# A change to a kernel

A Trainium2 kernel in raw Bass. Each change is traced through the code before it is run; then its result is given, and at the end why.

## The inputs

From the reference program:

~~~python
D_MODEL = 1024
BATCH = 1
SEQ = 1024
DEPTH = 2
DEC_BATCH = 8
DEC_SEQ = 4
PAST_LEN = 512
PAGE_SIZE = 128
N_MIXERS = 2
N_A_LAYERS = (DEPTH + 1) // 2
N_B_LAYERS = DEPTH // 2
N_HEADS = 8
HEAD_DIM = D_MODEL // N_HEADS
N_KV_HEADS = 2
GROUP = N_HEADS // N_KV_HEADS
IDX_HEADS = 8
IDX_DIM = 64
TOPK_MAX = 256
Q_BLOCK = 128
POOL_WINDOWS = (2, 4, 8, 16)
N_POOL_GROUPS = len(POOL_WINDOWS)
POOL_GROUP_DIM = D_MODEL // N_POOL_GROUPS
POOL_STATE = max(POOL_WINDOWS) - 1
D_FF = 4 * D_MODEL
RMS_EPS = 1e-6
Q_W = N_HEADS * HEAD_DIM
KV_W = N_KV_HEADS * HEAD_DIM
QI_W = IDX_HEADS * IDX_DIM
PROJ_SPLITS = (Q_W, Q_W + KV_W, Q_W + 2 * KV_W, Q_W + 2 * KV_W + QI_W, Q_W + 2 * KV_W + QI_W + IDX_DIM)
D_PROJ = Q_W + 2 * KV_W + QI_W + IDX_DIM + IDX_HEADS
kernel_name = 'dsa_pool_hybrid_step'
_drawn_inputs = setup_inputs
def setup_inputs(seed: int = 0) -> dict:
    key = jax.random.key(seed)
    ks = jax.random.split(key, 24)
    f32 = jnp.float32
    n_pages = PAST_LEN // PAGE_SIZE
    n_used = DEC_BATCH * n_pages
    n_pool = n_used + n_used // 4
    def nrm(k, shape, s):
        return jax.random.normal(k, shape, f32) * s
    page_table = jax.random.permutation(ks[6], n_pool)[:n_used].reshape(DEC_BATCH, n_pages).astype(jnp.int32)
    return {
        'x_prompt': nrm(ks[0], (BATCH, SEQ, D_MODEL), 1.0),
        'x_sample': nrm(ks[1], (DEC_BATCH, DEC_SEQ, D_MODEL), 1.0),
        'cache_k': nrm(ks[2], (N_A_LAYERS, n_pool, PAGE_SIZE, N_KV_HEADS, HEAD_DIM), 1.0),
        'cache_v': nrm(ks[3], (N_A_LAYERS, n_pool, PAGE_SIZE, N_KV_HEADS, HEAD_DIM), 1.0),
        'cache_kidx': nrm(ks[4], (N_A_LAYERS, n_pool, PAGE_SIZE, IDX_DIM), 1.0),
        'state_pool': nrm(ks[5], (N_B_LAYERS, DEC_BATCH, POOL_STATE, D_MODEL), 1.0),
        'page_table': page_table,
        'c_prompt': nrm(ks[7], (BATCH, D_MODEL), 1.0),
        'c_sample': nrm(ks[8], (DEC_BATCH, D_MODEL), 1.0),
        'norm_mix_g': 1.0 + nrm(ks[9], (DEPTH, D_MODEL), 0.05),
        'norm_ffn_g': 1.0 + nrm(ks[10], (DEPTH, D_MODEL), 0.05),
        'w_mod': nrm(ks[11], (DEPTH, D_MODEL, 6 * D_MODEL), 0.5 * D_MODEL ** -0.5),
        'b_mod': nrm(ks[12], (DEPTH, 6 * D_MODEL), 0.02),
        'dsa_w_in': nrm(ks[13], (N_A_LAYERS, D_MODEL, D_PROJ), D_MODEL ** -0.5),
        'dsa_w_o': nrm(ks[14], (N_A_LAYERS, N_HEADS * HEAD_DIM, D_MODEL), (N_HEADS * HEAD_DIM) ** -0.5),
        'pool_w': nrm(ks[15], (N_B_LAYERS, N_POOL_GROUPS, POOL_GROUP_DIM, POOL_GROUP_DIM), POOL_GROUP_DIM ** -0.5),
        'pool_scale': 1.0 + nrm(ks[16], (N_B_LAYERS, D_MODEL), 0.1),
        'w_up': nrm(ks[17], (DEPTH, D_MODEL, D_FF), D_MODEL ** -0.5),
        'w_down': nrm(ks[18], (DEPTH, D_FF, D_MODEL), D_FF ** -0.5),
        'final_norm_g': 1.0 + nrm(ks[19], (D_MODEL,), 0.05),
    }
def setup_inputs(seed=0):
    import zlib
    import numpy as np
    out = dict(_drawn_inputs(seed))
    spreads = {}
    factors = {}
    for name, (base, spread) in spreads.items():
        noise = np.random.default_rng([zlib.crc32(name.encode()), seed]).standard_normal(out[name].shape)
        drawn = base * np.exp(spread * noise) if base else spread * noise
        out[name] = __import__('jax').numpy.asarray(drawn.astype(out[name].dtype))
    for name, factor in factors.items():
        out[name] = (out[name] * factor).astype(out[name].dtype)
    return out
~~~

## The kernel

This version passes the check below. Parts that the changes do not touch are left out, as marked.

~~~python
from contextlib import ExitStack
import numpy as np
import concourse.bass as bass
from concourse import mybir
ALU = mybir.AluOpType
ACT = mybir.ActivationFunctionType
F32 = mybir.dt.float32
F32R = mybir.dt.float32r
I32 = mybir.dt.int32
D = 1024
SEQ = 1024
NB = 8
DT = 4
# ... lines 14 to 16 left out
HEADS = 8
# ... lines 18 to 22 left out
TOPK = 256
PS = 15
QW, KW, IW = HEADS * HD, KV * HD, IH * ID
EPS = 1e-6
P = 128
KT8 = D // P
NS = NB * DT
ROWS = SEQ + NS
NC = 3
CW = ROWS // NC
LASTP = SEQ - 2 * CW
TILES = SEQ // P
NVEC = 6 * KT8
UNIT = KT8 * P
SL = PAST + DT
SAMPLE_K = min(TOPK, SL // 4)
# ... lines 39 to 44 left out
TILE_OF = [6, 4, 5, None, 7, 2, 3]
COL_OF = {t: c for c, t in enumerate(TILE_OF)}
LATE, EARLY = slice(0, 4), slice(4, 7)
LATE_V, LATE_A, EARLY_A, EARLY_V = [0, 1], [2, 3], [4, 5], 6
SIGNED = slice(2, 6)
S_COL = COL_OF[None]
BITS = 31
SR = 4
AHEAD = 3
FB = 8
# ... lines 55 to 61 stand in the diff
G_O = G_IN + 3 * N_IN
G_MLP0 = G_O + 24
G_POOL = G_MLP0 + 24 * FB
G_MLP1 = G_POOL + 24
C_ID, C_CM, C_ONE, C_EH, C_SEL, C_RB, C_CMS, C_INV = 0, 128, 256, 260, 388, 452, 708, 712
C_K = C_INV + 64
C_1 = C_K + 35
C_FOLD = C_1 + P
C_ALL = C_FOLD + 9
MG = 4
MGW = P // MG
def constants():
# ... lines 74 to 91 left out
    ks = np.array([SAMPLE_K if t is None else TOPK for t in TILE_OF])
# ... lines 93 to 96 left out
def hybrid_step(nc, x_prompt, x_sample, cache_k, cache_v, cache_kidx, state_pool, page_table, c_prompt, c_sample,
# ... lines 98 to 100 left out
    with ctx:
        top = [(nc.sbuf_base + 63) // 64 * 64]
        def at(name, shape, dt, offset):
            assert offset + 4 * int(np.prod(shape[1:])) <= nc.sbuf_usable_end, name
            return nc.alloc_sbuf_tensor_at(name, shape, dt, offset=offset)
        def sb(name, shape, dt=F32):
# ... lines 107 to 116 left out
        cst = sb("cst", [P, C_ALL])
        mod = sb("mod", [P, 2, NVEC, 9])
# ... lines 119 to 131 left out
        hhi = sb("hhi", [P, KT8, ROWS], F32R)
        hlo = sb("hlo", [P, KT8, ROWS], F32R)
# ... lines 134 to 158 left out
        nv, nr, ny, nz = (put(name, [P, TILES + 1]) for name in ("nv", "nr", "ny", "nz"))
        diag = put("diag", [P, TILES + 1, P])
        tt = put("tt", [P, 4, CW])
        ts = put("ts", [P, KT8, NS])
# ... lines 163 to 227 left out
        def bank(i):
            return pair[i // 2][:, i % 2, :]
        def wide(i):
            return pair[i][:, :, :].rearrange("p a b -> p (a b)")
        ident = cst[:, C_ID:C_ID + P]
# ... lines 233 to 250 left out
        up_ready, up_empty = sem("up_ready"), sem("up_empty")
        down_ready, down_empty = sem("down_ready"), sem("down_empty")
        square_done, hid_square, hid_ready = sem("square_done"), sem("hid_square"), sem("hid_ready")
        sqx_ready, acc_done = sem("sqx_ready"), sem("acc_done")
        acc_first, sq_ready, sq_used = sem("acc_first"), sem("sq_ready"), sem("sq_used")
        stat_mm, nr_ready, ny_ready, diag_ready, root_mm = (sem(n) for n in (
            "stat_mm", "nr_ready", "ny_ready", "diag_ready", "root_mm"))
        t_ready, hh_ready, hs_done, hf_ready = sem("t_ready"), sem("hh_ready"), sem("hs_done"), sem("hf_ready")
        vchain, pchain = sem("vchain"), sem("pchain")
# ... lines 260 to 283 left out
        split_hi, vlo, gated, lo_done = sem("split_hi"), sem("vlo"), sem("gated"), sem("lo_done")
# ... lines 285 to 295 left out
        def chain(eng, ins, key, signal):
            eng.wait_ge(signal, signalled(ins, key, signal))
# ... lines 298 to 307 left out
        MOD_LIST = ([(0, m) for m in range(M_FIRST)] + [(1, m) for m in range(MOD_STEPS)]
                    + [(0, m) for m in range(M_FIRST, MOD_STEPS)])
        def load_mod_step(sp, n, dst, signal):
            layer, m = MOD_LIST[n]
            sp.dma_start(dst, w_mod[layer, :, m * 256:(m + 1) * 256].rearrange(
                "(k p) c -> p k c", p=P)).then_inc(signal, 16)
        M_INDEX, M_SELECT = 8, 30
# ... lines 315 to 321 left out
        def mod_product(pe, out, weights, ks=range(KT8)):
# ... lines 323 to 333 left out
        def mod_bias(dve, n, src):
            layer, m = MOD_LIST[n]
            dve.wait_ge(mod_t, n + 1)
            dve.tensor_tensor(mod[:, layer, 2 * m:2 * m + 2, :], src[:, 0:18].rearrange("p (a b) -> p a b", a=2),
                              bmod[:, NVEC * layer + 2 * m:NVEC * layer + 2 * m + 2].unsqueeze(2)
                              .to_broadcast([P, 2, 9]), ALU.add).then_inc(mod_done, 1)
# ... lines 340 to 350 left out
        def raw_count(u):
            return 16 * (u // 2 + 1)
        def load_unit(sp, u, dst, src, first=False):
            if not first:
                sp.wait_ge(hi_ready, u - 1)
                sp.wait_ge(lo_ready, u - 1)
            sp.dma_start(dst, src).then_inc(raw_in[u % 2], 16)
        def raw8(slot):
            return wraw[:, slot, :].rearrange("p (k c) -> p k c", k=KT8)
        def split_unit_hi(act, u, slot, landed, free):
            act.wait_ge(raw_in[slot], landed)
            if free is not None:
                act.wait_ge(*free)
            act.activation(whi[:, slot, :], wraw[:, slot, :], ACT.Copy).then_inc(hi_ready, 1)
        def split_unit_lo(pool, u, slot):
            pool.wait_ge(hi_ready, u + 1)
            pool.tensor_tensor(wlo[:, slot, :], wraw[:, slot, :], whi[:, slot, :], ALU.subtract).then_inc(lo_ready, 1)
        FIRST = [(0, 0), (1, 0), (0, 1), (1, 1), (0, 2), (1, 2)]
        IN_TURN = FIRST + [(d, c) for d in range(2, KT8) for c in range(NC)]
        def turn_bank(d, c):
# ... lines 371 to 377 stand in the diff
        def products(pe, out, slot, w, cols, ks, hi, lo, c, ready=None):
            wh = whi[:, slot, :].rearrange("p (k c) -> p k c", c=w)
            wl = wlo[:, slot, :].rearrange("p (k c) -> p k c", c=w)
            r = slice(c * CW, (c + 1) * CW)
            for n, (kw, kr) in enumerate(ks):
                if ready is not None:
                    ready(c, kr)
                a, b = wh[:, kw, cols], wl[:, kw, cols]
                pe.matmul(out, a, hi[:, kr, r], start=(n == 0), stop=False)
                pe.matmul(out, a, lo[:, kr, r], start=False, stop=False)
                last = pe.matmul(out, b, hi[:, kr, r], start=False, stop=(n == len(ks) - 1))
            return last
        def residual(dve, g, c, d, layer, gate, ps=None):
            dve.wait_ge(down_ready, g + 1)
            dve.wait_ge(down_empty, g)
            ps = bank(3 + c) if ps is None else ps
            n = CW if c < 2 else LASTP
            xs = x[:, d, c * CW:c * CW + n]
            ins = dve.scalar_tensor_tensor(out=xs, in0=ps[:, 0:n], scalar=mod[:, layer, gate + d, 0:1], in1=xs,
                                           op0=ALU.mult, op1=ALU.add)
            if c == 2:
                tmp = small[:, 32:64]
                dve.tensor_tensor(tmp.rearrange("p (b t) -> p b t", t=DT),
                                  ps[:, LASTP:CW].rearrange("p (b t) -> p b t", t=DT),
                                  mod[:, layer, gate + d, 1:9].unsqueeze(2).to_broadcast([P, NB, DT]),
                                  ALU.mult).then_inc(gated, 1)
                return True
            ins.then_inc(down_empty, 1)
            return False
        def residual_end(dve, gate_count, d):
            dve.wait_ge(gated, gate_count)
            xs = x[:, d, SEQ:ROWS]
# ... lines 410 to 465 stand in the diff
            chain(dve, dve.tensor_tensor(ts[:], x[:, :, SEQ:ROWS], roots(dve, n, SEQ, ROWS).unsqueeze(1)
                                         .to_broadcast([P, KT8, NS]), ALU.mult), "v", vchain)
            for t in range(DT):
                src = four(ts[:])[:, :, :, t]
                ins = dve.tensor_tensor(src, src, mod[:, layer, shift + 8:shift + 16, 1:9], ALU.mult)
            chain(dve, ins, "v", vchain)
            for t in range(DT):
                ins = dve.tensor_tensor(four(dst)[:, :, :, t], four(ts[:])[:, :, :, t],
                                        mod[:, layer, shift:shift + 8, 1:9], ALU.add)
            return ins
# ... lines 476 to 482 left out
        def shifted(act, i, layer, shift, dst):
            c, d = divmod(i, KT8)
            w = CW if c < 2 else LASTP
            return act.activation(dst[:, d, c * CW:c * CW + w], tt[:, i % 4, 0:w], ACT.Identity,
                                  bias=mod[:, layer, shift + d, 0:1])
        def split_rows_scalar(act, n, layer, shift):
            tb = T_BASE[split_norms[n]]
            for i in range(24):
                if i == 16:
                    act.wait_ge(t_ready, tb + 17)
                    act.activation(hhi[:, :, SEQ:ROWS], ts[:], ACT.Copy).then_inc(hh_ready, 1)
                act.wait_ge(t_ready, tb + i + 1 + i // 16)
# ... lines 495 to 501 stand in the diff
                r = slice(c * CW, c * CW + w)
                dve.wait_ge(hh_ready, base + i + 1 + i // 16)
                dve.scalar_tensor_tensor(out=hlo[:, d, r], in0=tt[:, i % 4, 0:w],
                                         scalar=mod[:, layer, shift + d, 0:1], in1=hhi[:, d, r],
                                         op0=ALU.add, op1=ALU.subtract).then_inc(lo_done, 1)
            norm_diagonals(dve, n)
            for i in range(24):
                if i == 16:
                    sample_scaled(dve, n, layer, shift, ts[:]).then_inc(t_ready, 1)
                    dve.wait_ge(hh_ready, base + 17)
# ... lines 512 to 524 stand in the diff
            def _(sp):
                sp.dma_start(cst[:], consts).then_inc(cst_in, 16)
                sp.dma_start(crow[0:1, :], c_prompt).then_inc(crow_in, 16)
                sp.dma_start(crow[1:9, :], c_sample).then_inc(crow_in, 16)
                def load_mod(n):
                    if n >= 4:
                        sp.wait_ge(mod_mm, n - 3)
                    load_mod_step(sp, n, mraw[:, n % 4], mraw_in[n % 4])
                def load_x(i):
                    if i >= 4:
                        sp.wait_ge(xt_ready, i - 3)
                    src = x_prompt[0, i * P:(i + 1) * P, :] if i < TILES else x_sample.rearrange("b t d -> (b t) d")
                    sp.dma_start(xrow[0:src.shape[0], i % 4, :], src).then_inc(xrow_in[i % 4], 16)
# ... lines 538 to 541 left out
                for i, src in enumerate((norm_mix_g, norm_ffn_g)):
                    sp.dma_start(vrow[16 * i:16 * i + 16, 0, :],
                                 src.rearrange("l (a b) -> (l a) b", b=P)).then_inc(vrow_in, 16)
# ... lines 545 to 641 left out
        with nc.Block() as block:
            @block.sync
            def _(sp):
                for u in range(2, N_IN):
                    cols = u_in_cols(u)
# ... lines 647 to 1178 left out
        with nc.Block() as block:
# ... lines 1180 to 1254 left out
            def _(dve):
# ... lines 1256 to 1293 left out
                for G in range(2):
                    dve.wait_ge(sres_t, G + 1)
                    for h in range(HEADS):
                        g = h // GROUP
                        src = bank(6 + G)[:, g * P:(g + 1) * P].rearrange("p (b h t) -> p h b t", h=HEADS, t=DT)
# ... lines 1299 to 1302 left out
        with nc.Block() as block:
# ... lines 1304 to 1352 left out
            def _(act):
# ... lines 1354 to 1365 left out
                for n in range(N + AHEAD):
                    if n < N:
                        L = P * (qk_list[n][0] + 1)
                        act.wait_ge(neg_done, n + 1)
                        act.activation(ss[:, n % SR, 0:L], ss[:, n % SR, 0:L], ACT.Exp,
                                       bias=small[:, 4 + n % SR:5 + n % SR],
# ... lines 1372 to 1382 left out
            def _(dve):
                def recip(n):
                    dve.wait_ge(exp_done, n + 1)
                    dve.reciprocal(small[:, 12 + n % SR:13 + n % SR], small[:, 8 + n % SR:9 + n % SR]).then_inc(rec_done, 1)
# ... lines 1387 to 1396 left out
                for n in range(N + AHEAD + 3):
                    if n < N:
# ... lines 1399 to 1409 left out
                        chain(dve, dve.tensor_tensor_reduce(ss[:, n % SR, 0:L], wide(1 + n % 2)[:, 0:L], mask, 1.0,
                                                            LEAST, ALU.add, ALU.max, small[:, n % SR:n % SR + 1]),
                              "v", vchain)
                        dve.tensor_scalar(small[:, 4 + n % SR:5 + n % SR], small[:, n % SR:n % SR + 1], -SC_ATT, None,
                                          ALU.mult).then_inc(neg_done, 1)
                    if 1 <= n <= N:
# ... lines 1416 to 1426 stand in the diff
                        "(k p) c -> p k c", p=P))
            @block.scalar
            def _(act):
                split_unit_hi(act, U_O, U_O % 2, raw_count(U_O), (down_ready, 3 * (U_O - 1)))
                for i in range(24):
                    c, k = divmod(i, KT8)
                    r = slice(c * CW, (c + 1) * CW)
                    act.activation(hhi[:, k, r], qt[:, k, r], ACT.Copy).then_inc(split_hi, 1)
# ... lines 1435 to 1481 stand in the diff
            order = [(f, c) for f in range(4) for c in range(NC)]
            order_first = FIRST + order[6:]
            def slot(k):
                return (u0 + k) % 2
            def up_bank(f, c, first):
                return bank(3 + c if first and f == 1 else c)
            with nc.Block() as block:
                @block.sync
                def _(sp):
# ... lines 1491 to 1495 left out
                    def load(u_wait, s, dst, src):
                        sp.wait_ge(hi_ready, u_wait)
                        sp.wait_ge(lo_ready, u_wait)
                        sp.dma_start(dst, src).then_inc(raw_in[s], 16)
                    def raw4(s):
                        return wraw[:, s, :].rearrange("p (k c) -> p k c", k=4)
                    def steps(i, ks):
                        for k in ks:
                            u = u0 + k - 1
                            if k < 4:
                                load(i * 8 + u, slot(k), raw8(slot(k)), up_src(i * 512, k))
                            else:
                                load(i * 8 + u, slot(k), raw4(slot(k)), down_src(i * 512, k - 4))
# ... lines 1509 to 1517 left out
                def _(act):
                    def unit(i, k):
                        landed = raw_count(u0 + k)
                        act.wait_ge(raw_in[slot(k)], i * 64 + landed)
                        if k < 2:
                            act.wait_ge(down_ready, i * 24 + (g0 - 6 + 6 * k))
                        elif k < 6:
                            done = 5 if k == 2 and isinstance(i, int) and i == 0 else 3 * (k - 1)
                            act.wait_ge(up_ready, i * 12 + (h0 + done))
                        else:
                            act.wait_ge(down_ready, i * 24 + (g0 + 6 * (k - 5)))
                        act.activation(whi[:, slot(k), :], wraw[:, slot(k), :], ACT.Copy).then_inc(hi_ready, 1)
                    def hidden(i, p, f, c, first):
                        act.wait_ge(up_ready, i * 12 + (h0 + p + 1))
                        if h0 + p >= 3:
                            act.wait_ge(hid_ready, i * 12 + (h0 + p - 2))
                        elif not isinstance(i, int):
                            act.wait_ge(hid_ready, i * 12 + (p - 2))
                        act.activation(relu[:, p % 3, :], up_bank(f, c, first)[:, 0:CW], ACT.Relu).then_inc(up_empty, 1)
                        act.wait_ge(up_empty, i * 12 + (h0 + p + 1))
                        act.activation(hidh[:, f, c * CW:(c + 1) * CW], relu[:, p % 3, :],
                                       ACT.Square).then_inc(square_done, 1)
                    def steps(i, ahead):
                        first = isinstance(i, int) and i == 0
                        behind = {4: 2, 5: 3, 8: 4, 11: 5} if first else {2: 2, 5: 3, 8: 4, 11: 5}
                        for p, (f, c) in enumerate(order_first if first else order):
                            hidden(i, p, f, c, first)
                            if p in behind:
                                unit(i, behind[p])
                        unit(i, 6)
                        unit(i, 7)
# ... lines 1549 to 1558 stand in the diff
                    steps(FB - 1, False)
                    for m in range(KT8):
                        for c in range(NC):
                            act.wait_ge(down_empty, 24 * (FB - 1) + g0 + 3 * m + c + 1)
# ... lines 1563 to 1573 stand in the diff
                def _(pe):
                    def weights(i, k):
# ... lines 1576 to 1586 stand in the diff
                                     [(k, k) for k in range(KT8)], hhi, hlo, c,
                                     ready=norm_rows(pe, split_norms[n_in]) if first and p < 6 else None
                                     ).then_inc(up_ready, 1)
                        for m in range(KT8):
                            if m % 2 == 0:
                                weights(i, 4 + m // 2)
                            for c in range(NC):
                                if m == 0:
                                    pe.wait_ge(hid_ready, i * 12 + (h0 + 10 + c))
                                pe.wait_ge(down_empty, i * 24 + (g0 + 3 * m + c - 2))
# ... lines 1597 to 1603 stand in the diff
                    pe.wait_ge(up_empty, h0 + 12 * FB)
                    norm_tensor(pe, n_out)
                @block.vector
                def _(dve):
                    def steps(i, first=False):
                        for p, (f, c) in enumerate(order_first if first else order):
                            g = h0 + p
                            dve.wait_ge(up_empty, i * 12 + (g + 1))
                            dve.tensor_tensor(squ[:, p % 3, :], relu[:, p % 3, :], relu[:, p % 3, :],
                                              ALU.mult).then_inc(hid_square, 1)
                            dve.wait_ge(square_done, i * 12 + (g + 1))
                            dve.wait_ge(hid_square, i * 12 + (g + 1))
                            dve.tensor_tensor(hidl[:, f, c * CW:(c + 1) * CW], squ[:, p % 3, :],
                                              hidh[:, f, c * CW:(c + 1) * CW], ALU.subtract).then_inc(hid_ready, 1)
                        for m in range(KT8):
                            for c in range(NC):
                                if residual_at(i, 24, g0 + 3 * m + c, c, m):
                                    dve.wait_ge(gated, i * 8 + (gates0 + m + 1))
                                    xs = x[:, m, SEQ:ROWS]
# ... lines 1623 to 1629 stand in the diff
        mlp_block(0, U_MLP0, G_MLP0, KT8)
        with nc.Block() as block:
            @block.sync
            def _(sp):
                sp.dma_start(srow[:], state_pool[0].rearrange("b s d -> (b s) d")).then_inc(srow_in, 16)
            @block.tensor
            def _(pe):
                norm_spread(pe, 2)
                pe.wait_ge(srow_in, 16)
                for k in range(KT8):
                    ins = pe.transpose(bank(k // 4)[:, (k % 4) * 120:(k % 4 + 1) * 120], srow[:, k * P:(k + 1) * P],
                                       ident_of(120))
                ins.then_inc(srow_t, 1)
            @block.scalar
# ... lines 1644 to 1650 stand in the diff
                norm_diagonals(dve, 2)
                for i in range(24):
                    if i >= 4:
                        dve.wait_ge(hf_ready, i - 3)
                    scaled(dve, 2, i, 1, 0).then_inc(t_ready, 1)
                sample_scaled(dve, 2, 1, 0, hf[:, :, SEQ:ROWS])
        with nc.Block() as block:
# ... lines 1658 to 1668 left out
            def _(act):
                act.wait_ge(srow_t, 1)
                for a in range(2):
                    act.activation(exs[:, 4 * a:4 * a + 4, :, 0:PS],
                                   bank(a)[:, 0:480].rearrange("p (k b s) -> p k b s", k=4, b=NB),
                                   ACT.Copy).then_inc(srow_done, 1)
                def upper(d):
                    act.wait_ge(pooled_done, d + 1)
                    act.activation(hhi[:, d, :], pooled[:, d % 2, :], ACT.Copy).then_inc(pooled_hi, 1)
# ... lines 1678 to 1698 left out
            def windows(eng, d, key, signal):
                src, dst = ext[:, d % 2], ext[:, 2 + d % 2]
                for k in range(d // 2 + 1):
                    n = 1 << k
                    lo = 2 * n - 1
# ... lines 1704 to 1708 left out
                    src, dst = dst, src
# ... lines 1710 to 1745 left out
            def _(dve):
# ... lines 1747 to 1756 left out
                def lower(d):
                    dve.wait_ge(pooled_hi, d + 1)
                    dve.tensor_tensor(hlo[:, d, :], pooled[:, d % 2, :], hhi[:, d, :], ALU.subtract).then_inc(vlo, 1)
                for g in range(4):
                    w = 2 << g
                    e = exs[:, 2 * g:2 * g + 2]
                    for k in range(g + 1):
                        n = 1 << k
                        lo = 2 * n - 1
# ... lines 1766 to 1770 left out
                    for d in (2 * g, 2 * g + 1):
                        dve.wait_ge(ext_ready, d + 1)
                        if d % 2 == 0:
                            src = windows(dve, d, "v", vchain)
# ... lines 1775 to 1875 left out
    for i, shape in enumerate(_OUTS):
# ... lines 1877 to 1880 left out
~~~

## The check

Each version is built for the chip and then run in the instruction-level simulator with its race detector on. The run must end, and the outputs must be finite and agree with the reference within bounds. A version can fail by a data race, a semaphore race, a deadlock, NaN or inf, wrong values, a read of memory that it has not written, or a refusal by the build. The simulator fills memory that was never written with NaN and refuses most reads of bytes that still belong to an earlier tile.

## Change 1, to the kernel above

~~~diff
--- before.py
+++ after.py
@@ -55,7 +55,7 @@
 U_IN, N_IN = 0, 17
 U_KIWI = 12
 U_O = U_IN + N_IN
-U_MLP0 = U_O + 8
+U_MLP0 = U_O + 16
 U_POOL = U_MLP0 + 8 * FB
 U_MLP1 = U_POOL + 2
 G_IN = 0
@@ -371,7 +371,10 @@
             return bank(c if d == 1 else 3 + c)
         def norm_rows(pe, sn):
             def ready(c, k):
-                pe.wait_ge(lo_done, 24 * sn + 8 * c + k + 1)
+                if sn == split_norms[1]:
+                    pe.wait_ge(lo_done, L_BASE[sn] + 8 * (c // 2) + k + 1)
+                else:
+                    pe.wait_ge(lo_done, L_BASE[sn] + 8 * c + k + 1)
                 if c == 2 and k == 0:
                     pe.wait_ge(hs_done, sn + 1)
             return ready
@@ -410,56 +413,98 @@
             dve.tensor_tensor(xs, xs, small[:, 32:64], ALU.add).then_inc(down_empty, 1)
         acc_rows = acc[:, :, :].rearrange("p c w -> p (c w)")
         split_norms = {0: 0, 1: 1, 3: 2}
-        T_BASE = (0, 25, 74)
+        T_BASE = (0, 25, 66)
+        H_BASE = (0, 25, 42)
+        L_BASE = (0, 24, 40)
+        PHASED = (1,)
+        FRONT = 2 * CW
+        PART0 = [n + sum(p < n for p in PHASED) for n in range(5)]
+        ROOT0 = [(TILES + 1) * n + sum(p < n for p in PHASED) for n in range(5)]
+        def part_cols(n, part):
+            return slice(0, TILES + 1) if n not in PHASED else (slice(0, 6), slice(6, TILES + 1))[part]
+        def sq_place(n, d, c):
+            if n not in PHASED:
+                return 21 * (n - 1) + 3 * (d - 1) + c
+            return 21 * (n - 1) + (2 * (d - 1) + c if c < 2 else 14 + d - 1)
+        def sq_before(n, d, c):
+            return sq_place(n, d - 1, c) + 1
         def square(act, n, d, c):
             src = x[:, d, c * CW:(c + 1) * CW]
             if d == 0:
                 act.activation(acc[:, c, :], src, ACT.Square).then_inc(acc_first, 1)
                 return
-            i = 21 * (n - 1) + 3 * (d - 1) + c
+            i = sq_place(n, d, c)
             if i >= 4:
                 act.wait_ge(sq_used, i - 3)
             act.activation(sq[:, i % 4, :], src, ACT.Square).then_inc(sq_ready, 1)
-        def add_squares(pool, n, d):
-            for c in range(NC):
-                i = 21 * (n - 1) + 3 * (d - 1) + c
+        def add_squares(pool, n, d, chunks=range(NC)):
+            for c in chunks:
+                i = sq_place(n, d, c)
                 if d == 1:
                     pool.wait_ge(acc_first, 3 * (n - 1) + c + 1)
                 else:
-                    pool.wait_ge(sq_used, i - 2)
+                    pool.wait_ge(sq_used, sq_before(n, d, c))
                 pool.wait_ge(sq_ready, i + 1)
                 pool.tensor_tensor(acc[:, c, :], acc[:, c, :], sq[:, i % 4, :], ALU.add).then_inc(sq_used, 1)
         ROW0 = [P * t for t in range(TILES)] + [ROWS - P]
-        def norm_tensor(pe, n):
-            for t, r in enumerate(ROW0):
+        ROW0_PHASED = [0, P, 2 * P, 3 * P, 4 * P, FRONT - P, FRONT, FRONT + P, ROWS - P]
+        STAT = 400
+        def stat(n, cols):
+            return bank(5 if n in PHASED else 0)[:, STAT + cols.start:STAT + cols.stop]
+        def norm_tensor(pe, n, part=0):
+            cols = part_cols(n, part)
+            for t in range(cols.start, cols.stop):
+                r = (ROW0_PHASED if n in PHASED else ROW0)[t]
                 if n:
-                    pe.wait_ge(sq_used, 21 * n - 2 + (r + P - 1) // CW)
-                ins = pe.matmul(bank(0)[:, t:t + 1], acc_rows[:, r:r + P], cst[:, C_ONE:C_ONE + 1], start=True,
-                                stop=True)
+                    pe.wait_ge(sq_used, sq_place(n, KT8 - 1, (r + P - 1) // CW) + 1)
+                ins = pe.matmul(stat(n, slice(t, t + 1)), acc_rows[:, r:r + P], cst[:, C_ONE:C_ONE + 1],
+                                start=True, stop=True)
             ins.then_inc(stat_mm, 1)
-        def norm_root(act, n):
-            act.wait_ge(nr_ready, n + 1)
-            act.activation(ny[:], nr[:], ACT.Sqrt).then_inc(ny_ready, 1)
-        def norm_diagonals(dve, n):
-            dve.wait_ge(stat_mm, n + 1)
-            chain(dve, dve.tensor_scalar(nv[:], bank(0)[:, 0:TILES + 1], EPS, None, ALU.add), "v", vchain)
-            dve.reciprocal(nr[:], nv[:]).then_inc(nr_ready, 1)
-            dve.wait_ge(ny_ready, n + 1)
-            chain(dve, dve.tensor_tensor(nr[:], ny[:], ny[:], ALU.mult), "v", vchain)
-            chain(dve, dve.scalar_tensor_tensor(out=nr[:], in0=nr[:], scalar=-0.5, in1=nv[:], op0=ALU.mult,
-                                                op1=ALU.mult), "v", vchain)
-            chain(dve, dve.scalar_tensor_tensor(out=nz[:], in0=nr[:], scalar=1.5, in1=ny[:], op0=ALU.add,
-                                                op1=ALU.mult), "v", vchain)
-            for t in range(TILES + 1):
-                dve.tensor_scalar(diag[:, t, :], ident, nz[:, t:t + 1], None, ALU.mult).then_inc(diag_ready, 1)
-        def norm_spread(pe, n):
-            for t in range(TILES + 1):
-                pe.wait_ge(diag_ready, (TILES + 1) * n + t + 1)
-                out = wide(3)[:, t * P:(t + 1) * P] if t < TILES else bank(5)[:, 0:NS]
-                src = diag[:, t, :] if t < TILES else diag[:, t, P - NS:P]
-                pe.matmul(out, cst[:, C_1:C_1 + P], src, start=True, stop=True).then_inc(root_mm, 1)
+        def norm_root(act, n, part=0):
+            cols = part_cols(n, part)
+            act.wait_ge(nr_ready, PART0[n] + part + 1)
+            act.activation(ny[:, cols], nr[:, cols], ACT.Sqrt).then_inc(ny_ready, 1)
+        def norm_diagonals(dve, n, part=0):
+            cols = part_cols(n, part)
+            v, r, y, z = nv[:, cols], nr[:, cols], ny[:, cols], nz[:, cols]
+            k = cols.stop - cols.start
+            dve.wait_ge(stat_mm, PART0[n] + part + 1)
+            chain(dve, dve.tensor_scalar(v, stat(n, cols), EPS, None, ALU.add), "v",
+                  vchain)
+            dve.reciprocal(r, v).then_inc(nr_ready, 1)
+            dve.wait_ge(ny_ready, PART0[n] + part + 1)
+            chain(dve, dve.tensor_tensor(r, y, y, ALU.mult), "v", vchain)
+            chain(dve, dve.scalar_tensor_tensor(out=r, in0=r, scalar=-0.5, in1=v, op0=ALU.mult, op1=ALU.mult), "v",
+                  vchain)
+            chain(dve, dve.scalar_tensor_tensor(out=z, in0=r, scalar=1.5, in1=y, op0=ALU.add, op1=ALU.mult), "v", vchain)
+            dve.tensor_tensor(diag[:, cols, :], ident.unsqueeze(1).to_broadcast([P, k, P]),
+                              z.unsqueeze(2).to_broadcast([P, k, P]), ALU.mult).then_inc(diag_ready, 1)
+        def norm_spread(pe, n, part=0):
+            cols = part_cols(n, part)
+            pe.wait_ge(diag_ready, PART0[n] + part + 1)
+            def spread(out, t, lo):
+                pe.matmul(out, cst[:, C_1:C_1 + P], diag[:, t, lo:lo + out.shape[1]], start=True,
+                          stop=True).then_inc(root_mm, 1)
+            if n not in PHASED:
+                for t in range(TILES):
+                    spread(wide(3)[:, t * P:(t + 1) * P], t, 0)
+            elif part == 0:
+                for t in range(5):
+                    spread(wide(3)[:, t * P:(t + 1) * P], t, 0)
+                spread(wide(3)[:, 5 * P:FRONT], 5, 6 * P - FRONT)
+            else:
+                for t in (6, 7):
+                    r = ROW0_PHASED[t]
+                    spread(wide(3)[:, r:r + P], t, 0)
+                spread(wide(3)[:, FRONT + 2 * P:SEQ], 8, FRONT + 2 * P - ROW0_PHASED[8])
+            if cols.stop == TILES + 1:
+                spread(bank(5)[:, 0:NS], TILES, P - NS)
         def roots(dve, n, lo, hi):
-            dve.wait_ge(root_mm, (TILES + 1) * n + (4 * ((hi + 511) // 512) if hi <= SEQ else TILES + 1))
+            if n in PHASED:
+                done = 6 if hi <= FRONT else TILES + 2
+            else:
+                done = 4 * ((hi + 511) // 512) if hi <= SEQ else TILES + 1
+            dve.wait_ge(root_mm, ROOT0[n] + done)
             return wide(3)[:, lo:hi] if hi <= SEQ else bank(5)[:, lo - SEQ:hi - SEQ]
         def sample_scaled(dve, n, layer, shift, dst):
             four = lambda a: a.rearrange("p k (b t) -> p k b t", t=DT)
@@ -495,7 +540,7 @@
                 shifted(act, i, layer, shift, hhi).then_inc(hh_ready, 1)
         def split_rows_vector(dve, n, layer, shift):
             sn = split_norms[n]
-            base = 25 * sn
+            base = H_BASE[sn]
             def lower(i):
                 c, d = divmod(i, KT8)
                 w = CW if c < 2 else LASTP
@@ -512,13 +557,59 @@
                     dve.tensor_tensor(hlo[:, :, SEQ:ROWS], ts[:], hhi[:, :, SEQ:ROWS],
                                       ALU.subtract).then_inc(hs_done, 1)
                 if i >= 4:
-                    dve.wait_ge(lo_done, 24 * sn + i - 3)
+                    dve.wait_ge(lo_done, L_BASE[sn] + i - 3)
                 scaled(dve, n, i, layer, shift).then_inc(t_ready, 1)
                 if i >= 2:
                     lower(i - 2)
             lower(22)
             lower(23)
-            dve.wait_ge(lo_done, 24 * sn + 24)
+            dve.wait_ge(lo_done, L_BASE[sn] + 24)
+        SN1 = split_norms[1]
+        tt_front = at("tt_front", [P, 2, FRONT], F32, tt.manual_sbuf_range[0])
+        BACK = SEQ - FRONT
+        def front_scaled(dve, k, layer, shift):
+            if k >= 2:
+                dve.wait_ge(lo_done, L_BASE[SN1] + k - 1)
+            dve.scalar_tensor_tensor(out=tt_front[:, k % 2, :], in0=x[:, k, 0:FRONT],
+                                     scalar=mod[:, layer, shift + 8 + k, 0:1], in1=roots(dve, 1, 0, FRONT),
+                                     op0=ALU.mult, op1=ALU.mult).then_inc(t_ready, 1)
+        def front_shifted(act, k, layer, shift):
+            act.wait_ge(t_ready, T_BASE[SN1] + k + 1)
+            act.activation(hhi[:, k, 0:FRONT], tt_front[:, k % 2, :], ACT.Identity,
+                           bias=mod[:, layer, shift + k, 0:1]).then_inc(hh_ready, 1)
+        def front_lower(dve, k, layer, shift):
+            dve.wait_ge(hh_ready, H_BASE[SN1] + k + 1)
+            dve.scalar_tensor_tensor(out=hlo[:, k, 0:FRONT], in0=tt_front[:, k % 2, :],
+                                     scalar=mod[:, layer, shift + k, 0:1], in1=hhi[:, k, 0:FRONT],
+                                     op0=ALU.add, op1=ALU.subtract).then_inc(lo_done, 1)
+        def back_scalar(act, layer, shift):
+            act.wait_ge(t_ready, T_BASE[SN1] + KT8 + 1)
+            act.activation(hhi[:, :, SEQ:ROWS], ts[:], ACT.Copy).then_inc(hh_ready, 1)
+            for k in range(KT8):
+                act.wait_ge(t_ready, T_BASE[SN1] + KT8 + 1 + k + 1)
+                act.activation(hhi[:, k, FRONT:SEQ], tt[:, k % 4, 0:BACK], ACT.Identity,
+                               bias=mod[:, layer, shift + k, 0:1]).then_inc(hh_ready, 1)
+        def back_vector(dve, layer, shift):
+            def lower(k):
+                dve.wait_ge(hh_ready, H_BASE[SN1] + KT8 + 1 + k + 1)
+                dve.scalar_tensor_tensor(out=hlo[:, k, FRONT:SEQ], in0=tt[:, k % 4, 0:BACK],
+                                         scalar=mod[:, layer, shift + k, 0:1], in1=hhi[:, k, FRONT:SEQ],
+                                         op0=ALU.add, op1=ALU.subtract).then_inc(lo_done, 1)
+            sample_scaled(dve, 1, layer, shift, ts[:]).then_inc(t_ready, 1)
+            for k in range(KT8):
+                if k >= 4:
+                    dve.wait_ge(lo_done, L_BASE[SN1] + KT8 + k - 3)
+                dve.scalar_tensor_tensor(out=tt[:, k % 4, 0:BACK], in0=x[:, k, FRONT:SEQ],
+                                         scalar=mod[:, layer, shift + 8 + k, 0:1], in1=roots(dve, 1, FRONT, SEQ),
+                                         op0=ALU.mult, op1=ALU.mult).then_inc(t_ready, 1)
+                if k == 1:
+                    dve.wait_ge(hh_ready, H_BASE[SN1] + KT8 + 1)
+                    dve.tensor_tensor(hlo[:, :, SEQ:ROWS], ts[:], hhi[:, :, SEQ:ROWS], ALU.subtract).then_inc(hs_done, 1)
+                if k >= 2:
+                    lower(k - 2)
+            lower(KT8 - 2)
+            lower(KT8 - 1)
+            dve.wait_ge(lo_done, L_BASE[SN1] + 2 * KT8)
         NH = M_FIRST
         with nc.Block() as block:
             @block.sync
@@ -1416,11 +1507,18 @@
                         recip(n - 1)
                     if n >= AHEAD + 3 and (n - AHEAD - 2) % GROUP == 0:
                         take_pv(n - AHEAD - 3)
+        O_TURN = ([(0, 0), (1, 0), (0, 1), (1, 1)] + [(d, c) for d in range(2, KT8) for c in range(2)]
+                  + [(d, 2) for d in range(KT8)])
+        O_LAST = [max(p for p, (d, c) in enumerate(O_TURN) if d == j % KT8 and (c == 2) == (j >= KT8)) for j in range(16)]
+        O_UNIT_AT = {O_LAST[j - 2]: j for j in range(2, 18)}
+        B0 = 2 * KT8
+        def o_bank(p):
+            return bank(1 + p % 4)
         with nc.Block() as block:
             @block.sync
             def _(sp):
-                for u in range(U_O + 2, U_MLP0):
-                    load_unit(sp, u, raw8(u % 2), dsa_w_o[0, :, (u - U_O) * P:(u - U_O + 1) * P].rearrange(
+                for j in range(2, 16):
+                    load_unit(sp, U_O + j, raw8((U_O + j) % 2), dsa_w_o[0, :, (j % KT8) * P:(j % KT8 + 1) * P].rearrange(
                         "(k p) c -> p k c", p=P))
                 for k in range(2):
                     load_unit(sp, U_MLP0 + k, raw8((U_MLP0 + k) % 2), w_up[0, :, k * P:(k + 1) * P].rearrange(
@@ -1435,47 +1533,68 @@
                     if i == 7:
                         u = U_O + 1
                         split_unit_hi(act, u, u % 2, raw_count(u), (down_ready, 3 * (u - 1)))
-                for d in range(KT8):
-                    u = U_O + d + 2
-                    if u < U_MLP0:
-                        split_unit_hi(act, u, u % 2, raw_count(u), (down_ready, G_O + 5 if d == 0 else 3 * (u - 1)))
-                    for c in range(NC):
-                        act.wait_ge(down_empty, G_O + IN_TURN.index((d, c)) + 1)
-                        square(act, 1, d, c)
+                for p, (d, c) in enumerate(O_TURN):
+                    if p in O_UNIT_AT:
+                        u = U_O + O_UNIT_AT[p]
+                        split_unit_hi(act, u, u % 2, raw_count(u), (down_ready, G_O + p + 1))
+                    if B0 + 2 <= p < B0 + 6:
+                        if p == B0 + 2:
+                            norm_root(act, 1, 0)
+                        for k in (2 * (p - B0 - 2), 2 * (p - B0 - 2) + 1):
+                            front_shifted(act, k, 0, 24)
+                    act.wait_ge(down_empty, G_O + p + 1)
+                    square(act, 1, d, c)
             @block.gpsimd
             def _(pool):
                 for u in range(U_O, U_O + 2):
                     split_unit_lo(pool, u, u % 2)
-                for d in range(KT8):
-                    u = U_O + d + 2
-                    if u < U_MLP0:
+                for p, (d, c) in enumerate(O_TURN):
+                    if p in O_UNIT_AT:
+                        u = U_O + O_UNIT_AT[p]
                         split_unit_lo(pool, u, u % 2)
                     if d:
-                        add_squares(pool, 1, d)
+                        add_squares(pool, 1, d, (c,))
             @block.tensor
             def _(pe):
                 def row_parts(c, k):
                     pe.wait_ge(vlo, KT8 * c + k + 1)
-                for p, (d, c) in enumerate(IN_TURN):
-                    u = U_O + d
-                    if c == 0:
+                for p, (d, c) in enumerate(O_TURN):
+                    u = U_O + d + (KT8 if c == 2 else 0)
+                    if c != 1:
                         pe.wait_ge(hi_ready, u + 1)
                         pe.wait_ge(lo_ready, u + 1)
-                    if d >= 2:
-                        pe.wait_ge(down_empty, G_O + p - 2)
-                    products(pe, turn_bank(d, c)[:, 0:CW], u % 2, P, slice(0, P), [(k, k) for k in range(KT8)],
+                    if p >= 4:
+                        pe.wait_ge(down_empty, G_O + p - 3)
+                    products(pe, o_bank(p)[:, 0:CW], u % 2, P, slice(0, P), [(k, k) for k in range(KT8)],
                              hhi, hlo, c, ready=row_parts if d < 2 else None).then_inc(down_ready, 1)
-                norm_tensor(pe, 1)
+                    if p == B0 + 1:
+                        norm_tensor(pe, 1, 0)
+                    if p == B0 + 2:
+                        norm_spread(pe, 1, 0)
+                norm_tensor(pe, 1, 1)
             @block.vector
             def _(dve):
+                def add_up(p):
+                    d, c = O_TURN[p]
+                    if residual(dve, G_O + p, c, d, 0, 16, o_bank(p)):
+                        residual_end(dve, d + 1, d)
                 for i in range(24):
                     c, k = divmod(i, KT8)
                     r = slice(c * CW, (c + 1) * CW)
                     dve.wait_ge(split_hi, i + 1)
                     dve.tensor_tensor(hlo[:, k, r], qt[:, k, r], hhi[:, k, r], ALU.subtract).then_inc(vlo, 1)
-                for p, (d, c) in enumerate(IN_TURN):
-                    if residual(dve, G_O + p, c, d, 0, 16, turn_bank(d, c)):
-                        residual_end(dve, d + 1, d)
+                for p in range(B0 + 2):
+                    add_up(p)
+                norm_diagonals(dve, 1, 0)
+                for k in range(KT8):
+                    front_scaled(dve, k, 0, 24)
+                    if k:
+                        front_lower(dve, k - 1, 0, 24)
+                    if k % 2:
+                        add_up(B0 + 2 + k // 2)
+                front_lower(dve, KT8 - 1, 0, 24)
+                for p in range(B0 + 6, len(O_TURN)):
+                    add_up(p)
         def mlp_block(layer, u0, g0, gates0):
             h0 = 12 * FB * layer
             n_in, n_out = 2 * layer + 1, 2 * layer + 2
@@ -1549,10 +1668,14 @@
                         if ahead:
                             unit(i + 1, 0)
                             unit(i + 1, 1)
-                    norm_root(act, n_in)
-                    unit(0, 0)
-                    unit(0, 1)
-                    split_rows_scalar(act, n_in, layer, 24)
+                    if n_in in PHASED:
+                        norm_root(act, n_in, 1)
+                        back_scalar(act, layer, 24)
+                    else:
+                        norm_root(act, n_in)
+                        unit(0, 0)
+                        unit(0, 1)
+                        split_rows_scalar(act, n_in, layer, 24)
                     steps(0, True)
                     with act.Fori(1, FB - 1) as i:
                         steps(i, True)
@@ -1563,11 +1686,14 @@
                             square(act, n_out, m, c)
                 @block.gpsimd
                 def _(pool):
-                    with pool.Fori(0, FB) as i:
-                        for k in range(8):
+                    def steps(i, ks):
+                        for k in ks:
                             pool.wait_ge(hi_ready, i * 8 + (u0 + k + 1))
                             pool.tensor_tensor(wlo[:, slot(k), :], wraw[:, slot(k), :], whi[:, slot(k), :],
                                                ALU.subtract).then_inc(lo_ready, 1)
+                    steps(0, range(2 if n_in in PHASED else 0, 8))
+                    with pool.Fori(1, FB) as i:
+                        steps(i, range(8))
                     for m in range(1, KT8):
                         add_squares(pool, n_out, m)
                 @block.tensor
@@ -1576,11 +1702,11 @@
                         pe.wait_ge(hi_ready, i * 8 + (u0 + k + 1))
                         pe.wait_ge(lo_ready, i * 8 + (u0 + k + 1))
                     def steps(i, first):
-                        if first:
-                            weights(i, 1)
                         for p, (f, c) in enumerate(order_first if first else order):
-                            if c == 0 and not (first and f < 2):
+                            if c == 0:
                                 weights(i, f)
+                            if first and n_in in PHASED and p == 2:
+                                norm_spread(pe, n_in, 1)
                             if not (first and p < 6):
                                 pe.wait_ge(up_empty, i * 12 + (h0 + p - 2))
                             products(pe, up_bank(f, c, first)[:, 0:CW], slot(f), P, slice(0, P),
@@ -1597,7 +1723,8 @@
                                 products(pe, bank(3 + c)[:, 0:CW], slot(4 + m // 2), 256,
                                          slice((m % 2) * P, (m % 2 + 1) * P), [(k, k) for k in range(4)],
                                          hidh, hidl, c).then_inc(down_ready, 1)
-                    norm_spread(pe, n_in)
+                    if n_in not in PHASED:
+                        norm_spread(pe, n_in)
                     steps(0, True)
                     with pe.Fori(1, FB) as i:
                         steps(i, False)
@@ -1623,7 +1750,11 @@
                                     dve.tensor_tensor(xs, xs, small[:, 32:64], ALU.add).then_inc(down_empty, 1)
                     def residual_at(i, per, g, c, d):
                         return residual(dve, i * per + g, c, d, layer, 40)
-                    split_rows_vector(dve, n_in, layer, 24)
+                    if n_in in PHASED:
+                        norm_diagonals(dve, n_in, 1)
+                        back_vector(dve, layer, 24)
+                    else:
+                        split_rows_vector(dve, n_in, layer, 24)
                     steps(0, True)
                     with dve.Fori(1, FB) as i:
                         steps(i)
@@ -1644,7 +1775,7 @@
             def _(act):
                 norm_root(act, 2)
                 for i in range(24):
-                    act.wait_ge(t_ready, 50 + i + 1)
+                    act.wait_ge(t_ready, 42 + i + 1)
                     shifted(act, i, 1, 0, hf).then_inc(hf_ready, 1)
             @block.vector
             def _(dve):
~~~

### Trace

1. Hunks in order.
- `U_MLP0` = U_O + 16 = 33, so U_POOL = 97 and U_MLP1 = 99.
- `norm_rows`: new `lo_done` targets.
- Norm helpers: `T_BASE`, `H_BASE`, `L_BASE`, `PART0`, `ROOT0`, `sq_place`. Statistics move to column 400 of bank 5 (n=1) or bank 0. One `diag_ready` per part.
- `split_rows_vector`: new bases.
- `front_*` and `back_*`: `tt_front` over `tt`; `hhi`, `hlo`, `ts`.
- W_o block: `O_TURN`, 16 units, banks 1 to 4, MLP0 units 0 and 1 split here.
- `mlp_block`: phased branches on ACT, Pool, PE, DVE.
- Norm 2: `t_ready` base 50 becomes 42.

2. Counts, with CW = 352, FRONT = 704, BACK = LASTP = 320.
- `t_ready`: norm 0 gives 25, phased norm 1 gives 8+1+8 = 17, total 42. Norm 2 adds 24, total 66 = `T_BASE[2]`.
- `hh_ready`: 25+17 = 42. `lo_done`: 24+16 = 40.
- `PART0` = 0,1,3,4,5. `ROOT0` = 0,9,19,28,37. Norm 1 spreads 6, then 4, total 10. `roots` waits 9+6 = 15 and 9+10 = 19.
All agree with the increments.

3. Units. `O_LAST` = 2,3,5,7,9,11,13,15,16..23, so unit j is split after `down_ready` ≥ G_O+p+1 for the last use p of unit j−2, which shares its slot. Unit 16 (u=33) comes at p=22, unit 17 at p=23. SP loads u=19..32, then 33 and 34; `load_unit` waits `hi_ready` and `lo_ready` ≥ u−1. Parity of 33 equals that of the old 25, and of 99 that of 91. Pool skips k=0,1 at i=0 in MLP0, so `lo_ready` stays continuous. The first `wlo` overwrite follows `hi_ready`, hence `down_ready`.

4. Banks. `o_bank(p)` reuses the bank of p−4 and waits `down_empty` ≥ G_O+p−3, the read of p−4. The first four products take banks 1 to 4 behind the previous block's end; the accumulations are one group at a time with `start=(n == 0)`. Bank 5 takes stats at columns 400..405 (PE, after p=17); DVE reads them behind `stat_mm` 2. Columns 406..408 are written after p=23; PE passed `diag_ready` 2 earlier, which follows that read. `wide(3)` (banks 6, 7) is written in columns 0:704 at p=18 and read by `front_scaled` behind `root_mm` 15. Part 1 writes 704:1024 in the next block. There PE writes `bank(5)[:, 0:NS]` behind `diag_ready` 3, after DVE's read of 406..408.

5. Does the product (f=1, c=2) in bank 5 overwrite sample roots still being read? At p=5 `ready` waits `lo_done` 24+8+k+1 and `hs_done` 2, both after `sample_scaled`. Closed. Banks 0, 3, 1, 4 at p=0..3 do not meet DVE's reads of banks 5 and 7.

6. Overwrite of `hhi[:, k, 0:704]` by `front_shifted` while W_o products run. Readers of chunks 0 and 1 end at p=15. The chain `t_ready` ← `root_mm` 15 comes from PE matmuls issued after p=18; the Trainium skill, "PSUM — Partial Sum Buffer", states matmuls start and complete in program order. Products p=16..23 read columns 704:1056 only. `hlo` follows through `hh_ready`.

7. `ready=row_parts if d < 2`: chunk 2 starts at p=16 with d=0 and waits `vlo` 17..24, so the late chunk is covered.

8. Deadlock around p=16..23. ACT: p=16,17 split units 10, 11 and square; PE `norm_tensor` part 0 waits `sq_used` 13 or 14, from Pool at p=14,15. DVE adds p=16,17, reads stats. ACT at p=18 waits `down_ready` 19 for unit 12, which PE gives with unit 10, then `norm_root`. PE then waits `diag_ready` 2, met. DVE order: scaled 0, scaled 1, lower 0, add 18, scaled 2. ACT order: shifted 0, 1, `down_empty` 19, unit 13 (needs product 19), shifted 2, 3. DVE: lower 1, scaled 3, lower 2 needs shifted 2, thus product 19, which needs unit 11 and `down_empty` 16, both met. p=20: product needs unit 12, `down_empty` 17. p=21: unit 13, 18. p=22: unit 14, 19. No cycle forms.

9. Squares. `sq_place` for n=1 follows `O_TURN`: (1,0)→0, (1,1)→1, ... (7,1)→13, (1,2)→14 ... 20. Slot reuse waits `sq_used` i−3. `sq_before` for n=2: 21+3(d−2)+c+1 = i−2, as before. `acc_first` arrives c=0,1,2. Part 0 rows reach 576..703, chunk 1; part 1 rows 704.., chunk 2, wait 21. `acc[:, 2]` is disjoint from the part 0 reads. Spread slices: tile 5 offset 64 width 64 gives rows 640..703; tile 8 offset 960−928 = 32 width 64 gives rows 960..1023; offset 96 gives 1024..1055. Correct, and no output crosses column 512.

10. `tt_front`: 2×704 = 4×352 floats, exactly `tt`. `front_scaled(k)` waits `lo_done` 24+k−1, lower k−2, which followed shifted k−2. `back_vector` writes `tt` in the next block under its own name before reading. k ≥ 4 waits 32+k−3, lower k−4. Do `tt`, `nv`, `diag` (placed with `put`) overlap `qt`, `sq`, `acc` or other W_o buffers, now that they are live inside that block? The placement lines are left out. For `qt`: DVE's reads are covered by the product p=16, which waits `vlo` 24 and whose `down_ready` DVE waits for, ACT's copies are covered by `split_hi`, so that overlap would be ordered.

11. Same-engine neighbours on DVE. `residual` p waits `down_empty` ≥ g, so `small[:, 32:64]` is rewritten only after the previous `residual_end`. Chunk 2 residuals now run back to back: p=17 waits G_O+17, the increment of `residual_end` for p=16. That increment sits on the sample add; the main `scalar_tensor_tensor` into `x[:, d, 704:1024]` carries none, as in the passing form. `front_scaled` reads `x[:, k, 0:704]`, written by p ≤ 15, completion known from the `down_empty` ≥ G_O+16 wait at p=16. `back_vector` reads x after the block end. In `norm_diagonals`, `diag` is written after the chain on z; part 1 uses columns 6..8, disjoint from part 0.

12. `gated`: d+1 for d=0..7 in order, total 8 = `gates0`.

13. MLP0 PE: `weights(i, f)` at c == 0 gives f=0 at p=0, f=1 at p=1, covering the removed `weights(i, 1)`. `norm_spread` part 1 stands before p=2 and needs DVE part 1, which needs ACT's `norm_root`, first in its stream. ACT runs `back_scalar` before `hidden`; PE at p<6 waits no `up_empty`, and each of the six has its own bank (0,3,1,4,2,5). p=6 waits `up_empty`. `ready` for c<2 waits 25..32, already met. `back_scalar`'s `hhi[:, :, SEQ:ROWS]` write follows W_o reads by the block boundary. Does DVE reading bank 7 collide with PE's spread? It waits `root_mm` 19, all four done.

14. Non-phased stats at bank 0 columns 400..408. For n=2, PE transposes into `bank(0)[:, 0:480]` after `norm_spread`, behind `diag_ready`. For n=3, product p=0 into bank 0 follows the spread likewise. Norm 0's callers are left out; they use the same helpers, and whether bank 0 column 400 holds live data there cannot be seen. The broadcast `tensor_tensor` has 3-D operands, both in SBUF from partition 0, a legal form.

15. Modulation gates: `front_scaled`, `front_shifted` and `front_lower` read `mod[:, 0, 24..39]` earlier than before, within the W_o block. `residual` there already reads index 16..23. `MOD_LIST` puts layer 0's late steps last; where `mod_bias` ends is left out.

16. No certain fault appears in the printed lines: counts match and no wait cycle forms. The riskiest new access is the overwrite of `hhi` and `hlo` columns 0:704 during the chunk 2 products, closed by `dve.wait_ge(root_mm, ROOT0[n] + done)`. The remaining risk is an unseen overlap of `tt`, `diag` or `nv`, which could show as a data race. The forecast is a pass.

Verdict before the run: it passes the check (chance of passing: 66 in 100).

### Result

The version passed the check. It also gave the right result on a Trainium2 chip.

## Why change 1 passed

A near version failed with a data race:

~~~text
PsumBankConflict: PSUM bank conflict (core 0): DVE READ(pair2) and the earlier PE WRITE(pair2) both use PSUM bank 5, partitions 0-31, and nothing orders them: the earlier instruction is PE instruction #7886 and engine DVE is only synchronized with PE instructions through #7884.
Prior Instruction I-12187 :  PE Matmult wait:S[sq_used]>=40 out=[dt.float32@pair2_set+913:[[1024, 128], [1, 1]]] in=[dt.float32@cst_49_set+256:[[948, 128], [1, 1]], dt.float32@acc_87_set+128:[[1056, 128], [1, 128]]] start_tensor_calc=True stop_tensor_calc=True tile_size=(128, 128) tile_position=(0, 0) 
[cut]
~~~

From that version to this one:

~~~diff
--- before.py
+++ after.py
@@ -450,4 +450,6 @@
         ROW0_PHASED = [0, P, 2 * P, 3 * P, 4 * P, FRONT - P, FRONT, FRONT + P, ROWS - P]
         STAT = 400
+        def stat(n, cols):
+            return bank(5 if n in PHASED else 0)[:, STAT + cols.start:STAT + cols.stop]
         def norm_tensor(pe, n, part=0):
             cols = part_cols(n, part)
@@ -456,5 +458,5 @@
                 if n:
                     pe.wait_ge(sq_used, sq_place(n, KT8 - 1, (r + P - 1) // CW) + 1)
-                ins = pe.matmul(bank(5)[:, STAT + t:STAT + t + 1], acc_rows[:, r:r + P], cst[:, C_ONE:C_ONE + 1],
+                ins = pe.matmul(stat(n, slice(t, t + 1)), acc_rows[:, r:r + P], cst[:, C_ONE:C_ONE + 1],
                                 start=True, stop=True)
             ins.then_inc(stat_mm, 1)
@@ -468,5 +470,5 @@
             k = cols.stop - cols.start
             dve.wait_ge(stat_mm, PART0[n] + part + 1)
-            chain(dve, dve.tensor_scalar(v, bank(5)[:, STAT + cols.start:STAT + cols.stop], EPS, None, ALU.add), "v",
+            chain(dve, dve.tensor_scalar(v, stat(n, cols), EPS, None, ALU.add), "v",
                   vchain)
             dve.reciprocal(r, v).then_inc(nr_ready, 1)
@@ -1727,4 +1729,5 @@
                     with pe.Fori(1, FB) as i:
                         steps(i, False)
+                    pe.wait_ge(up_empty, h0 + 12 * FB)
                     norm_tensor(pe, n_out)
                 @block.vector
~~~

The weak place is the bank that takes the norm statistics. The rule, from the Trainium skill, "PSUM — Partial Sum Buffer": two engines on one bank and quadrant collide even on different columns, so the guard is per bank.

The near version wrote every norm's statistics to `bank(5)[:, STAT + t:STAT + t + 1]`. The message names a PE matmul into `pair2` at 913 = 512 + 400 + 1: bank 5, tile 1. It waits `sq_used` ≥ 40 = 21 + 3·6 + 0 + 1, so it is norm 2 at the end of MLP0. That wait covers the squares only up to (m=7, c=0). The message as cut does not name the DVE read, but the printed waits leave one candidate. PE's `down_empty` wait before the product (m=7, c=2) covers every earlier read of bank 5, and the read of the statistics waits `stat_mm`. What remains is the last `residual`, m=7, c=2, reading `bank(3 + c)`, which nothing orders against that matmul.

`bank(5 if n in PHASED else 0)` moves the unphased norms back to bank 0, where ACT's last Relu read of `up_bank` is covered by `pe.wait_ge(up_empty, h0 + 12 * FB)`, a line the near version lacked; bank 0 without it was not run. Norm 1 may use bank 5 because `o_bank` takes only banks 1 to 4, the part 1 statistics and the sample spread follow a `diag_ready` wait, and the product (f=1, c=2) follows `hs_done`, after DVE's read of the sample roots.

The trace in hindsight. The forecast was right. Step 4 decided the phased norm: bank 5 lies outside `o_bank`, and `diag_ready` orders DVE's reads. Step 14 placed the unphased statistics in bank 0 but checked only later writers; it did not ask who still reads that bank when `norm_tensor(pe, n_out)` writes, the side on which the near version failed.

Step 8: "p=21: unit 13, 18. p=22: unit 14, 19" continues `down_empty` counts correctly (p−3), and the counts of steps 2 and 3 recount. 

Steps 10, 14 and 15 rested on left-out lines (placement of `tt`, `diag`, `nv`; norm 0's callers; the end of `mod_bias`); the pass and the chip run settle them.

To carry over. When one helper's PSUM output is moved to another bank, go through every caller and list which engines may still read that bank at that point, by bank and not by column; here `bank(3 + c)` of the last residual was still in use.
